# A change to a kernel

A Trainium2 kernel in Tile. Each change is traced through the code before it is run; then its result is given, and at the end why.

## The inputs

From the reference program:

~~~python
D_MODEL = 1024
BATCH = 1
SEQ = 1024
DEPTH = 1
GRID_W = 64
Q_BLOCK = 128
ROPE_THETA = 10000.0
EPS = 1e-6
MLA_HEADS = 8
MLA_NOPE_DIM = 64
MLA_ROPE_DIM = 32
MLA_V_DIM = 64
Q_LORA_RANK = 256
KV_LORA_RANK = 128
GQA_HEADS = 8
GQA_KV_HEADS = 2
GQA_HEAD_DIM = 64
IN_COLS = (Q_LORA_RANK, KV_LORA_RANK, MLA_ROPE_DIM,
           GQA_HEADS * GQA_HEAD_DIM, GQA_KV_HEADS * GQA_HEAD_DIM, GQA_KV_HEADS * GQA_HEAD_DIM)
D_IN = sum(IN_COLS)
MLA_OUT = MLA_HEADS * MLA_V_DIM
GQA_OUT = GQA_HEADS * GQA_HEAD_DIM
D_MIX = MLA_OUT + GQA_OUT
D_FF = 2816
N_MOD = 9
kernel_name = "hybrid_mla_gqa_macaron_adaln_encoder"
_drawn_inputs = setup_inputs
def setup_inputs(seed: int = 0) -> dict:
    key = jax.random.key(seed)
    ks = jax.random.split(key, 24)
    D, L = D_MODEL, DEPTH
    def w(k, shape, fan_in, mult=1.0):
        return jax.random.normal(k, shape, jnp.float32) * (fan_in ** -0.5) * mult
    def gain(k, shape):
        return 1.0 + 0.02 * jax.random.normal(k, shape, jnp.float32)
    return {
        "x": jax.random.normal(ks[0], (BATCH, SEQ, D), jnp.float32),
        "c": jax.random.normal(ks[1], (BATCH, D), jnp.float32),
        "w_ada": w(ks[2], (L, D, N_MOD * D), D, 0.5),
        "b_ada": 0.02 * jax.random.normal(ks[3], (L, N_MOD * D), jnp.float32),
        "g_ffn1": gain(ks[4], (L, D)),
        "w1_gu": w(ks[5], (L, D, 2 * D_FF), D),
        "w1_down": w(ks[6], (L, D_FF, D), D_FF),
        "g_mix": gain(ks[7], (L, D)),
        "w_in": w(ks[8], (L, D, D_IN), D),
        "g_q_lat": gain(ks[9], (L, Q_LORA_RANK)),
        "w_uq": w(ks[10], (L, Q_LORA_RANK, MLA_HEADS * (MLA_NOPE_DIM + MLA_ROPE_DIM)), Q_LORA_RANK),
        "g_kv_lat": gain(ks[11], (L, KV_LORA_RANK)),
        "w_ukv": w(ks[12], (L, KV_LORA_RANK, MLA_HEADS * (MLA_NOPE_DIM + MLA_V_DIM)), KV_LORA_RANK),
        "g_qhead": gain(ks[13], (L, GQA_HEAD_DIM)),
        "g_khead": gain(ks[14], (L, GQA_HEAD_DIM)),
        "g_out_mla": gain(ks[15], (L, MLA_OUT)),
        "g_out_gqa": gain(ks[16], (L, GQA_OUT)),
        "w_out": w(ks[17], (L, D_MIX, D), D_MIX),
        "g_ffn2": gain(ks[18], (L, D)),
        "w2_gu": w(ks[19], (L, D, 2 * D_FF), D),
        "w2_down": w(ks[20], (L, D_FF, D), D_FF),
        "g_final": gain(ks[21], (D,)),
    }
def setup_inputs(seed=0):
    import zlib
    import numpy as np
    out = dict(_drawn_inputs(seed))
    spreads = {}
    factors = {'g_ffn1': 8.0,
     'g_mix': 8.0,
     'g_q_lat': 8.0,
     'g_kv_lat': 8.0,
     'g_qhead': 8.0,
     'g_khead': 8.0,
     'g_out_mla': 64.0,
     'g_out_gqa': 64.0,
     'g_ffn2': 22.379,
     'g_final': 7.561}
    for name, (base, spread) in spreads.items():
        noise = np.random.default_rng([zlib.crc32(name.encode()), seed]).standard_normal(out[name].shape)
        drawn = base * np.exp(spread * noise) if base else spread * noise
        out[name] = __import__('jax').numpy.asarray(drawn.astype(out[name].dtype))
    for name, factor in factors.items():
        out[name] = (out[name] * factor).astype(out[name].dtype)
    return out
~~~

## The kernel

This version passes the check below. Parts that the changes do not touch are left out, as marked.

~~~python
from contextlib import ExitStack
import numpy as np
import concourse.bass as bass
import concourse.tile as tile
from concourse import mybir
from concourse.masks import make_identity
from concourse._compat import with_exitstack
F32 = mybir.dt.float32
BF16 = mybir.dt.bfloat16
F32R = mybir.dt.float32r
AF = mybir.ActivationFunctionType
ALU = mybir.AluOpType
# ... lines 13 to 15 left out
P = 128
D = 1024
S = 1024
KT = D // P
NT = S // P
FF = 2816
NF = FF // P
H = 8
EPS = 1e-6
RING = 9
# ... lines 26 to 32 stand in the diff
    return ap.bitcast(F32)
class Stream:
    def __init__(self, nc, rawp, ring):
        self.nc, self.ring = nc, ring
        self.raw_pools = {"raw": (lambda: rawp.tile([P, 2048], F32, tag="raw", name="raw"), RAWB)}
# ... lines 38 to 40 left out
        self.live = self.freed = 0
        self.hold = self.hold_step = 10 ** 6
        self.raws, self.units = {}, {}
    def add(self, src, steps, raw="raw"):
        for st in steps:
            if isinstance(st, tuple):
                self.where[st[0]] = len(self.specs)
        self.specs.append((src, steps, raw))
    def _dma_ahead(self):
        while self.n_dma < min(self.hold, len(self.specs)):
            srcs, _, kind = self.specs[self.n_dma]
# ... lines 52 to 54 left out
            alloc, bufs = self.raw_pools[kind]
            if self.raw_live.get(kind, 0) + need > bufs:
                return
            for src in srcs if many else [srcs]:
# ... lines 59 to 61 left out
                raw = alloc()
# ... lines 63 to 75 left out
        hi = self.ring.tile([P, 512], F32R, tag="uh", name="uh")
# ... lines 77 to 81 left out
    def _step(self):
        self._dma_ahead()
        src, steps, kind = self.specs[self.i]
        assert self.n_dma > self.i
        raw = self.raws[self.i]
        st = steps[self.j]
# ... lines 88 to 100 left out
    def pump(self, n=2):
        while n and self.i < min(self.hold_step, len(self.specs)):
            if self._next_is_block() and self.live >= RING:
                break
            self._step()
            n -= 1
        self.live -= self.freed
        self.freed = 0
# ... lines 109 to 117 left out
    def upto(self, i):
        while self.i < i:
            assert not (self._next_is_block() and self.live >= RING)
            self._step()
# ... lines 122 to 125 left out
class Background:
    def __init__(self):
        self.gens = []
    def spawn(self, gen):
        self.gens.append(gen)
        return gen
    def step(self):
        for g in list(self.gens):
            if next(g, self) is self:
                self.gens.remove(g)
    def finish(self, *which):
        while any(g in self.gens for g in which) if which else self.gens:
            self.step()
@with_exitstack
def encoder_layer(ctx: ExitStack, tc: tile.TileContext, a: dict, out: bass.AP):
    nc = tc.nc
    const = ctx.enter_context(tc.tile_pool(name="const", bufs=1))
    ring = ctx.enter_context(tc.tile_pool(name="ring", bufs=RING))
    rawp = ctx.enter_context(tc.tile_pool(name="rawp", bufs=RAWB))
    tmp = ctx.enter_context(tc.tile_pool(name="tmp", bufs=6))
    sm = ctx.enter_context(tc.tile_pool(name="sm", bufs=4))
    sp = ctx.enter_context(tc.tile_pool(name="sp", bufs=4))
    dram = ctx.enter_context(tc.tile_pool(name="dram", bufs=1, space=DRAM))
    st = Stream(nc, rawp, ring)
    st.raw_pools["graw"] = (lambda: t2("graw"), 2)
    bg = Background()
# ... lines 152 to 158 left out
    def t4(name, dt=F32):
        pool, bufs = t4pool["p"]
        return pool.tile([P, 1024], dt, tag="t4", name=name, bufs=bufs)
    def t2(name, dt=F32):
        return tmp.tile([P, 512], dt, tag="t2", name=name, bufs=6)
    def small(n, name):
        return sm.tile([P, 16], F32, tag="small", name=name, bufs=18)[:, 0:n]
# ... lines 166 to 169 left out
    def inv_rms(ss, dims, r):
        v = small(ss.shape[1], "v")
        if isinstance(dims, int):
            nc.vector.tensor_scalar(v, ss, 1.0 / dims, EPS, op0=ALU.mult, op1=ALU.add)
        else:
            for i, d in enumerate(dims):
                nc.vector.tensor_scalar(v[:, i:i + 1], ss[:, i:i + 1], 1.0 / d, EPS, op0=ALU.mult, op1=ALU.add)
        nc.gpsimd.tensor_tensor(r, v, neghalf[:, 0:ss.shape[1]], op=ALU.pow)
# ... lines 178 to 180 left out
    ones = const.tile([P, P], F32, name="ones")
# ... lines 182 to 186 left out
    cact = const.tile([P, KT], F32, name="cact")
    xd = dram.tile([S, D], F32, name="xd")
    xd2 = dram.tile([S, D], F32, name="xd2")
    g_d = {nm: dram.tile([P, NF // 2, 512], F32, name=f"g_{nm}") for nm in ("A11", "A12", "A22", "S1", "S2", "S3", "S4")}
    ge_d = dram.tile([NE // 2, P, 512], F32, name="ge_d")
    gd = dram.tile([3, D], F32, name="gd")
# ... lines 193 to 199 left out
    vg_d = dram.tile([2, P, NT, P], F32, name="vg_d")
    modA = [const.tile([P, KT], F32, name=f"modA{i}") for i in range(3)]
    modB = [const.tile([P, KT], F32, name=f"modB{i}") for i in range(3)]
# ... lines 203 to 208 stand in the diff
    def use_banks(kinds):
        banks.update(kinds=kinds, n=0, pair=None)
    def ps2():
        return p2p.tile([P, 1024], F32, tag="ps2", name="ps2")
    def ps1():
        if banks["pair"] is not None:
            p = banks["pair"][:, 512:1024]
            banks["pair"] = None
            return p
        kind = banks["kinds"][banks["n"] % len(banks["kinds"])]
        banks["n"] += 1
        if kind[0] == "2":
            p = ps2()
            if kind == "2":
                banks["pair"] = p
            return p[:, 0:512]
        return (p0p if kind == "0" else p1p).tile([P, 512], F32, tag="ps1", name="ps1")
    use_banks(ALL_BANKS)
# ... lines 227 to 230 left out
    def ada_use(blk, kt):
        def use(raw):
# ... lines 233 to 238 left out
            acc = accs[blk]
# ... lines 240 to 245 left out
        for kt in range(KT):
            ada.add(a["w_ada"][kt * P:(kt + 1) * P, blk * D:(blk + 1) * D], [ada_use(blk, kt)])
    def mod_cols(blk, i, gcol=None):
        yield
        acc = accs.pop(blk)
        p = ps1()
        for m in range(KT):
            nc.tensor.matmul(p[:, m:m + 1], acc[:, m * P:(m + 1) * P], ones[:, 0:1], start=True, stop=True)
        yield
        if gcol is None:
            nc.vector.tensor_copy(modB[i], p[:, 0:KT])
        else:
            nc.vector.scalar_tensor_tensor(out=modA[i], in0=p[:, 0:KT], scalar=1.0,
                                           in1=cols[:, gcol:gcol + KT], op0=ALU.add, op1=ALU.mult)
    def mod_gate(blk, scale, dst):
        yield
        acc = accs.pop(blk)
        for n in range(2):
            ns = slice(n * 512, (n + 1) * 512)
            p = ps1()
            nc.tensor.matmul(p, ones, acc[:, ns], start=True, stop=True)
            g = t2("gtmp")
            nc.scalar.activation(g[0:1], p[0:1], AF.Copy, scale=scale)
            nc.sync.dma_start(gd[dst:dst + 1, ns], g[0:1])
    ada_done = {2: lambda: mod_gate(2, 0.5, 0), 4: lambda: mod_cols(4, 1, C_GM), 3: lambda: mod_cols(3, 1),
# ... lines 271 to 277 stand in the diff
        sumsq(xt, ss)
        yield
        r = small(1, "r")
        inv_rms(ss, D, r)
        yield
        xn = t4("xn")
        nc.vector.tensor_scalar(xn, xt, r, None, op0=ALU.mult)
        yield
        c, q = divmod(t, 4)
        qs = slice(q * P, (q + 1) * P)
        p = [ps1().rearrange("p (k q) -> p k q", k=4) for half in range(2)]
        for k in range(KT):
            nc.tensor.transpose(out=p[k // 4][:, k % 4, :], in_=xn[:, k * P:(k + 1) * P], identity=ident)
        h = hf[c][:, :, qs] if hf else t4("h").rearrange("p (k q) -> p k q", k=KT)
        for k in range(KT):
            nc.scalar.activation(h[:, k, :], p[k // 4][:, k % 4, :], AF.Identity,
                                 scale=modA[i][:, k:k + 1], bias=modB[i][:, k:k + 1])
        if hf:
            return
        yield
# ... lines 298 to 300 left out
        nc.vector.tensor_tensor(dl, h, f32(dh), op=ALU.subtract)
    def alloc_hT(pool):
        hTh = [pool.tile([P, KT, 512], F32R, tag=f"hTh{c}", name=f"hTh{c}") for c in range(2)]
        hTl = [pool.tile([P, KT, 512], F32R, tag=f"hTl{c}", name=f"hTl{c}") for c in range(2)]
        return hTh, hTl
    def gated_add(x, p, gate):
        y = t2("gy")[:, 0:x.shape[1]]
        nc.vector.tensor_tensor(y, p, gate, op=ALU.mult)
        nc.vector.tensor_tensor(x, x, y, op=ALU.add)
    def bcast_row(pool, src, name):
        r = pool.tile([P, src.shape[0]], F32, name=name, bufs=1)
# ... lines 312 to 322 stand in the diff
                tmps[nm] = sp.tile([P, 512], F32, tag="S", name="S")
                get = lambda v: tmps[v] if isinstance(v, str) else raw[:, A[v]]
                eng.tensor_tensor(tmps[nm], get(x), get(y), op=op)
            return f
        def blk(nm, v):
            if isinstance(v, str):
                return ((i, u, nm), None, lambda raw: tmps[v])
            return ((i, u, nm), A[v], None)
        direct = not early
        steps = [comb("S1", nc.gpsimd, 2, 3, ALU.add), comb("S3", nc.gpsimd, 0, 2, ALU.subtract)]
        if direct:
            steps.append(blk("A11", 0))
        steps += [comb("S2", nc.vector, "S1", 0, ALU.subtract), blk("S2", "S2")]
        if direct:
            steps.append(blk("A12", 1))
        steps += [blk("S1", "S1"), blk("S3", "S3"), comb("S4", nc.vector, 1, "S2", ALU.subtract), blk("S4", "S4"),
                  blk("A22", 3)]
        return [(src, steps)]
    gtp = {}
    class GateUp:
        def __init__(self, i):
            self.i, self.Bh, self.Bl = i, {}, {}
            self.c1, self.s, self.bank, self.g = {}, {}, {}, {}
        def alloc(self, pool, names):
            for k2 in range(2):
                for nm in names:
                    h = pool.tile([P, 2, 512], F32R, name=f"{nm}h{k2}")
                    l = pool.tile([P, 2, 512], F32R, name=f"{nm}l{k2}")
                    for e in range(2):
                        self.Bh[nm, 2 * k2 + e] = h[:, e, :]
                        self.Bl[nm, 2 * k2 + e] = l[:, e, :]
# ... lines 354 to 370 stand in the diff
                ks = slice(kk * P, (kk + 1) * P)
                f, l = start and kk == 0, stop and kk == 3
                bh, bl = self.Bh[bn, kk], self.Bl[bn, kk]
                nc.tensor.matmul(p, wh[:, ks], bh, start=f, stop=False, skip_group_check=True)
                nc.tensor.matmul(p, wh[:, ks], bl, start=False, stop=False, skip_group_check=True)
                nc.tensor.matmul(p, wl[:, ks], bh, start=False, stop=l, skip_group_check=True)
            if kks[-1] == 3:
                st.release((self.i, u, wn))
        def keep_p1(self, u):
            self.c1[u] = t2("c1")
            nc.scalar.copy(self.c1[u], self.bank[u])
        def post(self, u, i, c, p, add=None):
            fp, ab = divmod(u, 2)
            if ab == 0:
                s = self.s[fp, i, c] = gtp["s"]()
                if add is not None:
                    nc.vector.tensor_tensor(s, p, add, op=ALU.add)
                nc.scalar.activation(s, p if add is None else s, AF.Silu)
            else:
                s = self.s.pop((fp, i, c))
                g = gtp["g"]()
                if add is not None:
                    nc.vector.tensor_tensor(g, p, add, op=ALU.add)
                nc.vector.tensor_tensor(g, p if add is None else g, s, op=ALU.mult)
                self.g[G_NAME[i, c]] = g
                self.g_out(fp, G_NAME[i, c])
        def g_out(self, fp, nm):
            g = self.g
            def put(nm):
                (nc.sync if nm[0] == "A" else nc.gpsimd).dma_start(g_d[nm][:, fp, :], g[nm])
# ... lines 401 to 404 left out
            if nm != "A21":
                put(nm)
            if nm == "A11":
                comb("S3", "A11", "A21", ALU.subtract)
            if nm == "A22":
                comb("S1", "A21", "A22", ALU.add, "A21")
                comb("S2", "S1", "A11", ALU.subtract, "A11")
                comb("S4", "A12", "S2", ALU.subtract, "A12")
        def early(self, prepare):
# ... lines 414 to 421 stand in the diff
                    for u in (u0, u0 + 1):
                        nm = ("A11", "B11") if qq < 2 else ("A12", "B21")
                        k0 = 2 * (qq % 2)
                        self.prod(self.bank[u], u, *nm, (k0, k0 + 1), qq < 2, True)
                        if qq == 1:
                            self.keep_p1(u)
                    bg.step()
                    st.pump(1)
            for u in range(NE):
                self.post(u, 0, 0, self.bank[u])
# ... lines 432 to 437 stand in the diff
            for u in range(NU):
                early = u < NE
                if early and u % 2:
                    self.g["A21"] = gtp["g"]()
                    nc.sync.dma_start(self.g["A21"], ge_d[u // 2])
                if not early:
                    self.bank[u] = ps1()
                    self.prod(self.bank[u], u, "A11", "B11", K4, True, True)
                    self.keep_p1(u)
                    tick()
                c1 = self.c1.pop(u)
                b = ps1()
                self.prod(b, u, "S2", "T2", K4, True, True)
                u2 = t2("U2")
                nc.vector.tensor_tensor(u2, b, c1, op=ALU.add)
                tick()
                if not early:
# ... lines 455 to 483 left out
    def down_specs(i):
        for j, (an, bn) in enumerate(DOWN):
            for n, (k0, k1) in enumerate(CH):
# ... lines 487 to 493 left out
                steps = []
                for k in range(k0, k1):
                    sl = slice((k - k0) * 512, (k - k0 + 1) * 512)
                    def add(o, x, y, eng, op=ALU.subtract, k=k):
                        def f(raw):
                            at = lambda q: wq_at(q, k, k + 1)
                            if o is None:
                                wq["t"] = sp.tile([P, 512], F32, tag="S", name="S")
                            eng.tensor_tensor(wq["t"] if o is None else at(o), at(x), at(y), op=op)
                        return f
# ... lines 504 to 522 left out
    def down(i, x, gate, finish, before=None):
        acc = {}
# ... lines 525 to 542 left out
        for j, (c, half) in enumerate(((1, 0), (1, 0), (0, 0), (0, 1), (0, 1), (0, 0), (1, 1))):
# ... lines 544 to 554 left out
            for k in range(nk):
                for tt in range(4):
                    mms(s, tt, j, k, start and k == 0, k == KP - 1)
                st.release((i, DOWN[j][0], k), (i, DOWN[j][1], k))
                tick(6)
            if j < 6:
                bg.spawn(drain(acc[s], c, half, j == 5))
        for tt in range(4):
            for k in range(nk, KP):
                mms(0, tt, 6, k, False, k == KP - 1)
            t = 4 + tt
            gated_add(x[t][:, 512:1024], acc[0][tt], gate[:, 512:1024])
            finish(t)
            if tt == 3:
                use_banks(ALL_BANKS)
                for k in range(nk, KP):
                    st.release((i, DOWN[6][0], k), (i, DOWN[6][1], k))
            tick(6)
# ... lines 573 to 586 stand in the diff
        for j in range(2):
# ... lines 588 to 596 stand in the diff
    down_specs(1)
    def units(nm, r, n):
        per = 512 // n
        tot = a[r].shape[1] // n
        st.add(a[r], [((nm, k // per), slice(k * n, min(k + per, tot) * n), None) for k in range(0, tot, per)])
    units("b", "w_in_b", 256)
    for j in range(2):
        st.add(a["w_in_c"][j], [(("c", 4 * j + k), slice(k * 512, (k + 1) * 512), None) for k in range(4)])
    for j in range(2):
        st.add(a["w_in_a"][j], [(("a", 4 * j + k), slice(k * 416, (k + 1) * 416), None) for k in range(4)])
    st.add(a["w_uq_p"], [(("up", 0), slice(0, 512), None)])
    st.add(a["w_uk_uq"], [((nm, k), slice(o, o + 512), None)
                          for nm, k, o in (("uk", 0, 0), ("un", 0, 1024), ("un", 1, 1536), ("uk", 1, 512))])
    hold_o = len(st.specs)
    for c in range(2):
# ... lines 612 to 620 stand in the diff
    down_specs(2)
    T_NAMES = ("B22", "T1", "T2", "T3", "T4")
    G_NAME = {(0, 0): "A21", (1, 0): "A22", (0, 1): "A11", (1, 1): "A12"}
    def gu_pools(es):
        gp = es.enter_context(tc.tile_pool(name="gp", bufs=1))
# ... lines 626 to 629 left out
    rs = ExitStack()
    R1 = rs.enter_context(tc.tile_pool(name="R1", bufs=1, side="right"))
    ffn = GateUp(1)
    ffn.alloc(R1, ("B11", "B21"))
    ss_ = ExitStack()
    hs_ = ExitStack()
# ... lines 636 to 642 stand in the diff
        for t in ts:
            nc.sync.dma_start(x[t], a["x"][t * P:(t + 1) * P, :])
    def start_gen(t):
        ss = small(1, "ss")
        sumsq(x[t], ss)
        yield
        r = small(1, "r")
        inv_rms(ss, D, r)
        yield
        xn = t4("xn")
        nc.vector.tensor_scalar(xn, x[t], r, None, op0=ALU.mult)
        yield
        c, q = divmod(t, 4)
        for half in range(2):
            p = ps1().rearrange("p (k q) -> p k q", k=4)
# ... lines 658 to 660 left out
            nc.scalar.copy(hf[c][:, half * 4:half * 4 + 4, q * P:(q + 1) * P], p)
    rows = t2("rows")[0:NROW, 0:P]
    nc.scalar.dma_start(rows, a["rows"])
    x_loads(range(4))
    pc = ps1()
    nc.tensor.transpose(out=pc[:, 0:NROW], in_=rows, identity=ident[0:NROW, 0:NROW])
# ... lines 667 to 705 stand in the diff
        nc.vector.tensor_copy(modB[0][:, ks], p[:, 0:2])
        nc.vector.scalar_tensor_tensor(out=modA[0][:, ks], in0=p[:, 2:4], scalar=1.0,
                                       in1=cols[:, C_GF1 + 2 * q:C_GF1 + 2 * q + 2], op0=ALU.add, op1=ALU.mult)
# ... lines 709 to 725 stand in the diff
    hs_.close()
    gs = ExitStack()
    gup = gu_pools(gs)
    ada.raw_pools["raw"] = (lambda: gup.tile([P, D], F32, tag="ada", name="ada", bufs=2), 2)
    ada.hold = ada.hold_step = 10 ** 6
    st.hold, st.hold_step = hold_d1 + 2, hold_d1
    ffn.run()
    while ada.i < len(ada.specs):
        ada.pump(1)
    bg.finish()
    gs.close()
    rs.close()
    ds_ = ExitStack()
    dp = ds_.enter_context(tc.tile_pool(name="dp", bufs=1))
    t4pool["p"] = (dp, 4)
    def hT_pools(es, side):
        return [es[c].enter_context(tc.tile_pool(name=f"hT{c}", bufs=2, side=side)) for c in range(2)]
# ... lines 743 to 750 left out
    st.hold = st.hold_step = hold_o
# ... lines 752 to 761 left out
    norms = {}
# ... lines 763 to 766 left out
        norms[t] = bg.spawn(norm_gen(t, x[t], 1, hTh, hTl))
# ... lines 768 to 773 left out
    def in_proj(t, nm, n, last=None):
# ... lines 775 to 807 left out
    for nm, w in (("ct", 64), ("st", 64), ("cp", 32), ("sp", 32)):
# ... lines 809 to 835 left out
    def rope(dst, src, ctab, stab, n, nj):
# ... lines 837 to 844 left out
        for hf in range(2):
            nc.vector.tensor_tensor(wv[:, :, :, hf, :], sv[:, :, :, 1 - hf, :], tv[:, :, :, hf, :], op=ALU.mult)
        pr = t2("rpr")[:, 0:n * w].rearrange("p (h w) -> p h w", h=n)
        nc.vector.tensor_tensor(pr, src, ctab, op=ALU.mult)
        nc.vector.tensor_tensor(dst, pr, sw, op=ALU.add)
    def lat_gen(t, p):
        ts = slice(t * P, (t + 1) * P)
        junk = t2("junkA")
        ss = small(2, "ssA")
        nc.scalar.activation(junk[:, 0:256], p[:, 0:256], AF.Square, accum_out=ss[:, 0:1])
        nc.scalar.activation(junk[:, 256:384], p[:, 256:384], AF.Square, accum_out=ss[:, 1:2])
        nc.vector.tensor_copy(kraw[:, t, :], p[:, 384:416])
        yield
        r = small(2, "rA")
        inv_rms(ss, (256, 128), r)
        yield
        ln = t2("ln")
# ... lines 862 to 867 stand in the diff
        lt = t2("lt")
        for j in range(3):
            gc = gql[:, j:j + 1] if j < 2 else cols[:, C_GKV:C_GKV + 1]
            nc.scalar.activation(lt[:, j * P:(j + 1) * P], pt[:, j * P:(j + 1) * P], AF.Copy, scale=gc)
        yield
        lv = lt[:, 0:384].rearrange("p (j q) -> p j q", j=3)
        nc.vector.tensor_copy(lath[:, :, ts], lv)
        nc.vector.tensor_tensor(latl[:, :, ts], lv, f32(lath[:, :, ts]), op=ALU.subtract)
    def split_store(p, n, dst, late=False):
        hi = sp.tile([P, 512], F32R, tag="S", name="sph")
        lo = sp.tile([P, 512], F32R, tag="S", name="spl")
# ... lines 879 to 914 left out
    def mla_key_gen():
        yield
        rope(krr, kraw, tabs["cp"], tabs["sp"], NT, 8)
        yield
        for c in range(2):
            p = ps1()
# ... lines 921 to 923 left out
            yield
    qg = {}
    def query_gen(t, p):
        junk = t2("junkC")
        nc.scalar.activation(junk, p, AF.Square)
        yield
        ss = small(8, "ssC")
        nc.vector.tensor_reduce(ss, junk.rearrange("p (n w) -> p n w", w=64), axis=AX.X, op=ALU.add)
        r = small(8, "rC")
        inv_rms(ss, 64, r)
        yield
# ... lines 935 to 943 stand in the diff
        if t % 2 == 0:
            qg[0] = zp.tile([P, 4, 256], F32R, tag="qgh", name="qgh")
            qg[1] = zp.tile([P, 4, 256], F32R, tag="qgl", name="qgl")
        sl = slice((t % 2) * P, (t % 2 + 1) * P)
        pv = pq.rearrange("p (j q) -> p j q", j=4)
        nc.scalar.copy(qg[0][:, :, sl], pv)
        nc.vector.tensor_tensor(qg[1][:, :, sl], pv, f32(qg[0][:, :, sl]), op=ALU.subtract)
        if t % 2 == 1:
            cs = slice((t - 1) * P, (t + 1) * P)
            for s in range(2):
                nc.sync.dma_start(qg_d[s].rearrange("j p c -> p j c")[:, :, cs], f32(qg[s]))
    def nope(j, which, c):
        js = slice(j * P, (j + 1) * P)
        cs = slice(c * 512, (c + 1) * 512)
        p = ps1()
# ... lines 959 to 976 left out
            qp_st[0] = rawp.tile([P, 2048], F32R, tag="raw", name="qp").rearrange("p (s j c) -> p s j c", s=2, j=2)
# ... lines 978 to 984 left out
    def q_pe(t):
# ... lines 986 to 988 left out
        for k in range(2):
            ws = slice(k * 256, (k + 1) * 256)
# ... lines 991 to 997 left out
        vt = rawp.tile([P, 2048], F32R, tag="raw", name="vt")[:, 0:1024].rearrange("p (h e) -> p h e", h=H)
# ... lines 999 to 1045 left out
    def at_pool(name, bufs=1):
        return ats.enter_context(tc.tile_pool(name=name, bufs=bufs, side="right"))
# ... lines 1048 to 1098 left out
        po = p1p.tile([P, 512], F32, tag="ps1", name="po")
# ... lines 1100 to 1108 left out
        pr = p1p.tile([P, 512], F32, tag="ps1", name="pr")
# ... lines 1110 to 1128 left out
    for s in range(NQ + LAG + 3):
# ... lines 1130 to 1158 left out
        if 0 <= b < NQ:
            for n in range(2):
                nsl = slice(4 * n, 4 * n + 4)
                nc.vector.tensor_tensor(gr.pl[:, nsl, es], pts[n], f32(gr.ph[:, nsl, es]), op=ALU.subtract)
# ... lines 1163 to 1168 left out
        if s % 2 == 0 or s < FS:
            fill_step()
        if s % 2 or s < FS:
            bg.step()
        st.pump(1)
    assert not groups and not fill
    ats.close()
    ls_.close()
    use_banks(SIX)
    ws = ExitStack()
# ... lines 1179 to 1185 stand in the diff
    gout = t4w.tile([P, D], F32, name="gout", bufs=1)
    nc.sync.dma_start(gout, a["g_out"].partition_broadcast(P))
    gout = gout.rearrange("p (j w) -> p j w", j=8)
    def xw_load(t):
        x[t] = xwp.tile([P, D], F32, tag="xw", name="xw")
        nc.sync.dma_start(x[t], xd[t * P:(t + 1) * P, :])
    def o_gen(t):
        c, tt = divmod(t, 4)
        ss = small(2, "sso")
        junk = t2("junko")
        for n in range(2):
            nc.scalar.activation(junk.rearrange("p (j w) -> p j w", j=4), oall[c][:, 4 * n:4 * n + 4, tt, :], AF.Square,
                                 accum_out=ss[:, n:n + 1])
        yield
        r = small(2, "ro")
        inv_rms(ss, 512, r)
        yield
        on = t4("on").rearrange("p (j w) -> p j w", j=8)
        for n in range(2):
            nsl = slice(4 * n, 4 * n + 4)
# ... lines 1206 to 1213 stand in the diff
                nc.tensor.transpose(out=p[:, k, :], in_=on[:, 4 * n + k, :], identity=ident)
            nsl = slice(4 * n, 4 * n + 4)
# ... lines 1216 to 1225 stand in the diff
    for c in range(2):
        for n in range(4):
            nsl = slice(n * 256, (n + 1) * 256)
            for tt in range(4):
                t = 4 * c + tt
                bg.finish(ogens[t])
                p = ps1()
                for k in range(KT):
                    js = slice((k % 2) * 256, (k % 2 + 1) * 256)
                    uh, ul = st.get(("o", c, n, k // 2))
# ... lines 1236 to 1243 stand in the diff
                    if c == 1 and tt == 0:
                        hf[1] = hT_tile(hps[0], F32).rearrange("p (k q) -> p k q", k=KT)
                    nc.sync.dma_start(xd2[t * P:(t + 1) * P, :], x[t])
                    norms[t] = bg.spawn(norm_gen(t, x[t], 2, hf=hf))
                if tt == 3:
                    st.release(*[("o", c, n, j) for j in range(4)])
# ... lines 1250 to 1275 stand in the diff
    st.hold, st.hold_step = hold_d2 + 2, hold_d2
    ffn.run()
    gs.close()
    rs.close()
    fs = ExitStack()
    hps2 = hT_pools([fs, fs], "left")
    wq_start(2, lambda c: hT_tile(hps2[c], F32), fs.enter_context(tc.tile_pool(name="wq3", bufs=1)))
    dp = fs.enter_context(tc.tile_pool(name="dp2", bufs=1))
    t4pool["p"] = (dp, 3)
    x = [dp.tile([P, D], F32, name=f"z{t}") for t in range(NT)]
    st.hold = st.hold_step = 10 ** 6
# ... lines 1287 to 1290 left out
            nc.sync.dma_start(x[t], xd2[t * P:(t + 1) * P, :])
    x2_load(range(4, 8))
    gfin = dp.tile([P, D], F32, name="gfin")
    def before2(j):
# ... lines 1295 to 1301 stand in the diff
        r = small(1, "r")
        inv_rms(ss, D, r)
        yield
        y = t4("yo")
        nc.vector.scalar_tensor_tensor(out=y, in0=x[t], scalar=r, in1=gfin, op0=ALU.mult, op1=ALU.mult)
        nc.sync.dma_start(out[t * P:(t + 1) * P, :], y)
    down(2, x, gate, lambda t: bg.spawn(final_gen(t)), before2)
    bg.finish()
    fs.close()
def _layout(inp):
    g = {k: np.asarray(v) for k, v in inp.items()}
    o = {"x": g["x"][0], "w_ada": g["w_ada"][0], "b_ada": g["b_ada"][0].reshape(9, D)}
# ... lines 1314 to 1316 left out
    o["b_ada01"] = b.transpose(1, 0, 2).reshape(4, 512)
    w = g["w_ada"][0].reshape(2, 4, P, 9, D)[:, :, :, 0:2].reshape(2, 4, P, 2, 4, 256)
# ... lines 1319 to 1340 left out
    for cn, sn, dim in (("ct", "st", 64), ("cp", "sp", 32)):
# ... lines 1342 to 1348 left out
        for pos in (row, col):
            ang = (pos[:, None] * inv[None, :]).astype(np.float32)
            cc, s_ = np.cos(ang), np.sin(ang)
            cs += [cc, cc]
            sn_ += [-s_, s_]
        for nm, tb in ((cn, cs), (sn, sn_)):
# ... lines 1355 to 1370 left out
~~~

## The check

Each version is built for the chip and then run in the instruction-level simulator with its race detector on. The run must end, and the outputs must be finite and agree with the reference within bounds. A version can fail by a data race, a semaphore race, a deadlock, NaN or inf, wrong values, a read of memory that it has not written, or a refusal by the build. The simulator fills memory that was never written with NaN and refuses most reads of bytes that still belong to an earlier tile. Tile gives a tile its slot at its first write; tiles of one tag take their slots in the order in which the code first writes them, while other ready work may be reordered; a deadlock over slots is found when the kernel is built.

## Change 1, to the kernel above

~~~diff
--- before.py
+++ after.py
@@ -26,7 +26,10 @@
 RAWB = 2
 NE = 4
 TAIL = 3
-FS = 4
+YQ, YQ2, YL = 0, 1, 0
+QB = 1
+BN = 1
+FS = 2
 MLA_SCALE = 96.0 ** -0.5
 GQA_SCALE = 0.125
 def f32(ap):
@@ -203,6 +206,7 @@
     p0p = ctx.enter_context(tc.tile_pool(name="p0", bufs=3, space=PSUM))
     p2p = ctx.enter_context(tc.tile_pool(name="p2", bufs=2, space=PSUM))
     p1p = ctx.enter_context(tc.tile_pool(name="p1", bufs=1, space=PSUM))
+    BUT_ONE = ("0", "0", "0", "2", "2")
     SIX = ("0", "0", "0", "1", "2 low", "2 low")
     ALL_BANKS, PAIRS, SINGLES = ("0", "0", "0", "1", "2", "2"), ("2", "2"), ("0",)
     banks = {}
@@ -271,7 +275,7 @@
                 5: lambda: mod_gate(5, 1.0, 1), 7: lambda: mod_cols(7, 2, C_GF2), 6: lambda: mod_cols(6, 2),
                 8: lambda: mod_gate(8, 0.5, 2)}
     def sumsq(xt, ss):
-        junk = tmp.tile([P, D], BF16, tag="t2", name="junk", bufs=6)
+        junk = tmp.tile([P, D], BF16, tag="t2", name="junk", bufs=6)[:, 0:xt.shape[1]]
         nc.scalar.activation(junk, xt, AF.Square, accum_out=ss)
     def norm_gen(t, xt, i, hTh=None, hTl=None, hf=None):
         ss = small(1, "ss")
@@ -312,11 +316,13 @@
         nc.sync.dma_start(r, src.partition_broadcast(P))
         return r
     NU = NF
+    def first_spec(i, fp):
+        src = a[f"w{i}_gu"][fp, :, :, 0:1024].rearrange("e p c -> p e c")
+        return src, [((i, 2 * fp + e, nm), slice(e * 1024 + o, e * 1024 + o + 512), None)
+                     for nm, o in (("A11", 0), ("A12", 512)) for e in range(2)]
     def unit_specs(i, u, early):
         src = a[f"w{i}_gu"][u // 2, u % 2]
         A = [slice(j * 512, (j + 1) * 512) for j in range(4)]
-        if early == "first":
-            return [(src[:, 0:1024], [((i, u, "A11"), A[0], None), ((i, u, "A12"), A[1], None)])]
         tmps = {}
         def comb(nm, eng, x, y, op):
             def f(raw):
@@ -354,17 +360,19 @@
         def split_b(self, nm, kk, src, eng):
             nc.scalar.copy(self.Bh[nm, kk], src)
             eng.tensor_tensor(self.Bl[nm, kk], src, f32(self.Bh[nm, kk]), op=ALU.subtract)
-        def build(self, hf, kk):
+        def build(self, hf, kk, part):
             b11, b21, b12, b22 = hf[0][:, kk, :], hf[0][:, kk + 4, :], hf[1][:, kk, :], hf[1][:, kk + 4, :]
-            nc.gpsimd.tensor_tensor(b11, b12, b11, op=ALU.subtract)
-            self.split_b("B22", kk, b22, nc.vector)
-            nc.gpsimd.tensor_tensor(b12, b22, b12, op=ALU.subtract)
-            nc.vector.tensor_tensor(b22, b22, b11, op=ALU.subtract)
-            self.split_b("T2", kk, b22, nc.vector)
-            self.split_b("T1", kk, b11, nc.vector)
-            nc.vector.tensor_tensor(b21, b21, b22, op=ALU.subtract)
-            self.split_b("T3", kk, b12, nc.vector)
-            self.split_b("T4", kk, b21, nc.gpsimd)
+            if part == 0:
+                nc.gpsimd.tensor_tensor(b11, b12, b11, op=ALU.subtract)
+                self.split_b("T1", kk, b11, nc.vector)
+                nc.vector.tensor_tensor(b11, b22, b11, op=ALU.subtract)
+                self.split_b("T2", kk, b11, nc.vector)
+            else:
+                nc.gpsimd.tensor_tensor(b12, b22, b12, op=ALU.subtract)
+                self.split_b("T3", kk, b12, nc.vector)
+                self.split_b("B22", kk, b22, nc.gpsimd)
+                nc.vector.tensor_tensor(b21, b21, b11, op=ALU.subtract)
+                self.split_b("T4", kk, b21, nc.gpsimd)
         def prod(self, p, u, wn, bn, kks, start, stop):
             wh, wl = st.get((self.i, u, wn))
             for kk in kks:
@@ -414,8 +422,7 @@
             for u in range(NE):
                 self.bank[u] = ps1()
             for q in range(5):
-                if q < 4:
-                    prepare(q)
+                prepare(q)
                 for u0, qq in ((0, q), (2, q - 1)):
                     if not 0 <= qq < 4:
                         continue
@@ -432,6 +439,30 @@
                 self.bank[u] = None
                 if u % 2:
                     nc.sync.dma_start(ge_d[u // 2], self.g["A21"])
+        def early2(self, prepare):
+            K4 = (0, 1, 2, 3)
+            for u in range(NE):
+                self.bank[u] = ps1()
+                self.prod(self.bank[u], u, "A11", "B11", K4, True, True)
+                self.keep_p1(u)
+                st.pump(2)
+                if u == QB:
+                    builds = prepare()
+                if u >= QB:
+                    for k in range(BN):
+                        next(builds, None)
+                bg.step()
+            for u in range(NE):
+                self.prod(self.bank[u], u, "A12", "B21", K4, False, True)
+                self.post(u, 0, 0, self.bank[u])
+                self.bank[u] = None
+                if u % 2:
+                    nc.sync.dma_start(ge_d[u // 2], self.g["A21"])
+                st.pump(2)
+                for k in range(BN):
+                    next(builds, None)
+            for _ in builds:
+                pass
         def run(self):
             use_banks(SIX)
             K4 = (0, 1, 2, 3)
@@ -573,14 +604,9 @@
     acc01 = {}
     def use01(q, kt):
         def use(raw):
-            e = kt % 4
-            src = raw[:, e * 512:(e + 1) * 512]
-            cc = cact[:, kt:kt + 1]
-            if e == 3:
-                nc.gpsimd.tensor_scalar(acc01[q][2 + kt // 4], src, cc, None, op0=ALU.mult)
-                return
-            ac = acc01[q][e % 2]
-            nc.vector.scalar_tensor_tensor(out=ac, in0=src, scalar=cc, in1=ac, op0=ALU.mult, op1=ALU.add)
+            ac = acc01[q]
+            nc.vector.scalar_tensor_tensor(out=ac, in0=raw[:, kt % 4 * 512:(kt % 4 + 1) * 512], scalar=cact[:, kt:kt + 1],
+                                           in1=ac, op0=ALU.mult, op1=ALU.add)
         return use
     ends01 = []
     for q in range(4):
@@ -588,9 +614,7 @@
             st.add(a["w_ada01"][q, j], [use01(q, 4 * j + e) for e in range(4)], raw="raw01")
         ends01.append(len(st.specs))
         if q < 2:
-            for u in (2 * q, 2 * q + 1):
-                for src, steps in unit_specs(1, u, "first"):
-                    st.add(src, steps)
+            st.add(*first_spec(1, q))
     hold_u0 = len(st.specs) + 1
     gu_specs(1)
     hold_d1 = len(st.specs)
@@ -612,9 +636,8 @@
         for n in range(4):
             st.add(a["w_out_r"][n], [(("o", c, n, j), slice(j * 512, (j + 1) * 512), None) for j in range(4)])
     hold_f2 = len(st.specs)
-    for u in range(NE):
-        for src, steps in unit_specs(2, u, "first"):
-            st.add(src, steps)
+    for fp in range(NE // 2):
+        st.add(*first_spec(2, fp))
     hold_g2 = len(st.specs)
     gu_specs(2)
     hold_d2 = len(st.specs)
@@ -636,7 +659,7 @@
     hfp = hs_.enter_context(tc.tile_pool(name="hfp", bufs=2))
     hf = [hfp.tile([P, KT, 512], F32, tag="oh", name="hf") for c in range(2)]
     xs = ss_.enter_context(tc.tile_pool(name="xs", bufs=1, side="right"))
-    st.raw_pools["raw01"] = (lambda: xs.tile([P, 2048], F32, tag="raw01", name="raw01", bufs=3), 3)
+    st.raw_pools["raw01"] = (lambda: xs.tile([P, 2048], F32, tag="raw01", name="raw01", bufs=4), 4)
     t4pool["p"] = (xs, 2)
     x = [xs.tile([P, D], F32, name=f"x{t}") for t in range(NT)]
     def x_loads(ts):
@@ -667,39 +690,37 @@
     nc.vector.tensor_copy(cols, pc[:, 0:NROW])
     nc.scalar.activation(cact, cols[:, 0:KT], AF.Silu)
     def acc_new(q):
-        acc01[q] = [xs.tile([P, 512], F32, tag=f"acc{j}", name=f"acc{j}", bufs=2) for j in range(2)]
-        for ac in acc01[q]:
-            nc.gpsimd.memset(ac, 0.0)
-        acc01[q] += [xs.tile([P, 512], F32, tag="pp", name="pp", bufs=4) for j in range(2)]
-        nc.scalar.dma_start(acc01[q][0][0:1, :], a["b_ada01"][q:q + 1, :])
+        ac = xs.tile([P, 512], F32, tag="acc", name="acc", bufs=2)
+        nc.gpsimd.memset(ac, 0.0)
+        nc.scalar.dma_start(ac[0:1, :], a["b_ada01"][q:q + 1, :])
+        acc01[q] = ac
+    use_banks(BUT_ONE)
+    modp = p1p.tile([P, 512], F32, tag="ps1", name="modp")
     acc_new(0)
     acc_new(1)
     st.hold, st.hold_step = ends01[-1] + 2, ends01[-1]
     st._dma_ahead()
+    x_loads(range(4, 8))
     for t in range(4):
         bg.spawn(start_gen(t))
         bg.step()
     bg.finish()
     def modulate(c, k):
-        if c == 1:
-            nc.vector.tensor_scalar(hf[c][:, k, :], hf[c][:, k, :], modA[0][:, k:k + 1], modB[0][:, k:k + 1],
-                                    op0=ALU.mult, op1=ALU.add)
-            return
         nc.scalar.activation(hf[c][:, k, :], hf[c][:, k, :], AF.Identity,
                              scale=modA[0][:, k:k + 1], bias=modB[0][:, k:k + 1])
     def prepare1(q):
-        if q == 2:
+        if q == 4:
+            for kk in range(4):
+                ffn.build(hf, kk, 1)
+            return
+        if q == 1:
             for t in range(4, 8):
                 bg.spawn(start_gen(t))
                 bg.step()
-        st.upto(ends01[q] + (2 if q < 2 else 0))
-        if q == 1:
-            x_loads(range(4, 8))
-        p = ps1()
+        st.upto(ends01[q] + (1 if q < 2 else 0))
+        p = modp[:, 4 * q:4 * q + 4]
         for m in range(4):
-            for j, ac in enumerate(acc01[q]):
-                nc.tensor.matmul(p[:, m:m + 1], ac[:, m * P:(m + 1) * P], ones[:, 0:1], start=j == 0,
-                                 stop=j == len(acc01[q]) - 1)
+            nc.tensor.matmul(p[:, m:m + 1], acc01[q][:, m * P:(m + 1) * P], ones[:, 0:1], start=True, stop=True)
         if q < 2:
             acc_new(q + 2)
         ks = slice(2 * q, 2 * q + 2)
@@ -709,17 +730,16 @@
         for k in (2 * q, 2 * q + 1):
             modulate(0, k)
             ffn.split_b("B11" if k < 4 else "B21", k % 4, hf[0][:, k, :], nc.vector)
-        if q == 2:
+        if q == 3:
             bg.finish()
             ss_.close()
             R2.append(rs.enter_context(tc.tile_pool(name="R2", bufs=1, side="right")))
             ffn.alloc(R2[0], T_NAMES)
             st.hold, st.hold_step = hold_u0 + 1, hold_u0
-        if q >= 2:
-            for kk in (2 * q - 4, 2 * q - 3):
+            for kk in range(4):
                 modulate(1, kk)
                 modulate(1, kk + 4)
-                ffn.build(hf, kk)
+                ffn.build(hf, kk, 0)
     R2 = []
     gtp["s"], gtp["g"] = lambda: t2("es"), lambda: t2("eg")
     ffn.early(prepare1)
@@ -862,6 +882,8 @@
         nc.vector.tensor_scalar(ln[:, 0:256], p[:, 0:256], r[:, 0:1], None, op0=ALU.mult)
         nc.scalar.activation(ln[:, 256:384], p[:, 256:384], AF.Copy, scale=r[:, 1:2])
         yield
+        if YL:
+            yield
         pt = ps1()
         for j in range(3):
             nc.tensor.transpose(out=pt[:, j * P:(j + 1) * P], in_=ln[:, j * P:(j + 1) * P], identity=ident)
@@ -935,9 +957,13 @@
         qn = t2("qn").rearrange("p (h w) -> p h w", w=64)
         nc.vector.tensor_tensor(qn, p.rearrange("p (h w) -> p h w", w=64),
                                 r.unsqueeze(2).broadcast_to([P, 8, 64]), op=ALU.mult)
+        if YQ:
+            yield
         qr = t2("qr")
         rope(qr.rearrange("p (h w) -> p h w", w=64), qn, cq[:, t:t + 1, :], sq_[:, t:t + 1, :], 8, 16)
         yield
+        if YQ2:
+            yield
         pq = ps1()
         for j in range(4):
             nc.tensor.transpose(out=pq[:, j * P:(j + 1) * P], in_=qr[:, j * P:(j + 1) * P], identity=ident)
@@ -1179,7 +1205,9 @@
     wt = ExitStack()
     t4w = wt.enter_context(tc.tile_pool(name="t4w", bufs=3, side="right"))
     t4pool["p"] = (t4w, 3)
-    oTp = ws.enter_context(tc.tile_pool(name="oTp", bufs=6, side="right"))
+    oA = ExitStack()
+    oTpA = oA.enter_context(tc.tile_pool(name="oTpA", bufs=3))
+    oTp = ws.enter_context(tc.tile_pool(name="oTp", bufs=5, side="right"))
     xwp = ws.enter_context(tc.tile_pool(name="xwp", bufs=6, side="right"))
     oT, x, hf = {}, {}, {}
     gate = bcast_row(t4w, gd[1], "gate")
@@ -1206,8 +1234,9 @@
             nc.vector.scalar_tensor_tensor(out=on[:, nsl], in0=oall[c][:, nsl, tt, :], scalar=r[:, n:n + 1],
                                            in1=gout[:, nsl], op0=ALU.mult, op1=ALU.mult)
         yield
-        oh = oTp.tile([P, KT, P], F32R, tag="oth", name="oth")
-        ol = oTp.tile([P, KT, P], F32R, tag="otl", name="otl")
+        pool = oTpA if t < 3 else oTp
+        oh = pool.tile([P, KT, P], F32R, tag="oth", name="oth")
+        ol = pool.tile([P, KT, P], F32R, tag="otl", name="otl")
         for n in range(2):
             p = ps1().rearrange("p (k q) -> p k q", k=4)
             for k in range(4):
@@ -1216,10 +1245,15 @@
             nc.scalar.copy(oh[:, nsl, :], p)
             nc.vector.tensor_tensor(ol[:, nsl, :], p, f32(oh[:, nsl, :]), op=ALU.subtract)
         oT[t] = (oh, ol)
+    rs = ExitStack()
+    def b_gen():
+        for k in range(KT):
+            ffn.split_b("B11" if k < 4 else "B21", k % 4, hf[0][:, k, :], nc.vector)
+            yield
     ogens = {}
     for t in range(6):
         xw_load(t)
-    for t in range(6):
+    for t in range(5):
         ogens[t] = bg.spawn(o_gen(t))
         bg.step()
     norms = {}
@@ -1236,8 +1270,8 @@
                     mm3(p[:, 0:256], oT[t][0][:, k, :], oT[t][1][:, k, :], uh[:, js], ul[:, js], k == 0, k == KT - 1)
                 gated_add(x[t][:, nsl], p[:, 0:256], gate[:, nsl])
                 if n == 3:
-                    if c == 0 and tt < 2:
-                        ogens[6 + tt] = bg.spawn(o_gen(6 + tt))
+                    if c == 0 and tt < 3:
+                        ogens[5 + tt] = bg.spawn(o_gen(5 + tt))
                     if c == 0 and tt == 0:
                         bg.finish(*[ogens[j] for j in range(4)])
                         hf[0] = hT_tile(hps[0], F32).rearrange("p (k q) -> p k q", k=KT)
@@ -1250,26 +1284,29 @@
                 if c == 1 and n == 0 and tt < 2:
                     bg.finish(norms[tt])
                     xw_load(6 + tt)
+                if c == 1 and n == 0 and tt == 3:
+                    bg.finish(*[norms[t] for t in range(4)])
+                    oA.close()
+                    ffn = GateUp(2)
+                    ffn.alloc(rs.enter_context(tc.tile_pool(name="R1b", bufs=1)), ("B11", "B21"))
+                    bg.spawn(b_gen())
                 if c == 1 and n == 3:
                     st.hold, st.hold_step = hold_g2 + 1, hold_g2
                 tick()
-    bg.finish(*[norms[t] for t in range(4)])
-    rs = ExitStack()
-    ffn = GateUp(2)
-    ws.close()
-    R1 = rs.enter_context(tc.tile_pool(name="R1b", bufs=1))
-    ffn.alloc(R1, ("B11", "B21"))
-    def prepare2(q):
-        for k in (2 * q, 2 * q + 1):
-            ffn.split_b("B11" if k < 4 else "B21", k % 4, hf[0][:, k, :], nc.vector)
+    def prepare2():
+        bg.finish()
+        ws.close()
+        wt.close()
+        ffn.alloc(rs.enter_context(tc.tile_pool(name="R2b", bufs=1)), T_NAMES)
+        def builds():
+            for part in range(2):
+                for kk in range(4):
+                    ffn.build(hf, kk, part)
+                    yield
+        return builds()
     gtp["s"], gtp["g"] = lambda: t2("es"), lambda: t2("eg")
-    ffn.early(prepare2)
-    bg.finish()
-    wt.close()
-    R2 = rs.enter_context(tc.tile_pool(name="R2b", bufs=1))
-    ffn.alloc(R2, T_NAMES)
-    for kk in range(4):
-        ffn.build(hf, kk)
+    use_banks(ALL_BANKS)
+    ffn.early2(prepare2)
     hs[0].close()
     gs = ExitStack()
     gu_pools(gs)
@@ -1295,7 +1332,31 @@
         if j == 1:
             x2_load(range(4))
             nc.sync.dma_start(gfin, a["g_final"].partition_broadcast(P))
+        if j == 4:
+            for t in range(4, 8):
+                bg.spawn(first_half_gen(t))
+    first = {}
+    def first_half_gen(t):
+        ss = first[t] = small(2, "ss2")
+        sumsq(x[t][:, 0:512], ss[:, 0:1])
+        nc.gpsimd.tensor_tensor(x[t][:, 0:512], x[t][:, 0:512], gfin[:, 0:512], op=ALU.mult)
+        yield
     def final_gen(t):
+        if t >= 4:
+            ss = first[t]
+            sumsq(x[t][:, 512:1024], ss[:, 1:2])
+            v = small(1, "v")
+            nc.vector.tensor_tensor(v, ss[:, 0:1], ss[:, 1:2], op=ALU.add)
+            r = small(1, "r")
+            inv_rms(v, D, r)
+            y = t4("yo")
+            nc.vector.scalar_tensor_tensor(out=y[:, 512:1024], in0=x[t][:, 512:1024], scalar=r, in1=gfin[:, 512:1024],
+                                           op0=ALU.mult, op1=ALU.mult)
+            nc.scalar.activation(y[:, 0:512], x[t][:, 0:512], AF.Copy, scale=r)
+            nc.sync.dma_start(out[t * P:(t + 1) * P, 0:512], y[:, 0:512])
+            nc.sync.dma_start(out[t * P:(t + 1) * P, 512:1024], y[:, 512:1024])
+            yield
+            return
         ss = small(1, "ss")
         sumsq(x[t], ss)
         yield
~~~

### Trace

1. Hunks in order.
- Constants: `YQ, YQ2, YL = 0, 1, 0`, `QB = 1`, `BN = 1`, `FS` 4→2.
- `BUT_ONE`: bank rotation without p1p.
- `sumsq`: junk sliced to the input width.
- `first_spec`: one raw tile holds A11/A12 of two units.
- `build` split into parts 0 and 1; T2 is now formed in `b11`.
- `early`: `prepare(4)` is called; new `early2`.
- `use01`: one accumulator per q, VectorE only.
- Spec lists use `first_spec`; `raw01` bufs 3→4.
- `acc_new` one tile; `modp` in p1p; `x_loads(4..8)` earlier; `prepare1` reordered; pool close moves to q==3.
- Extra yields in `lat_gen` (off) and `query_gen` (`YQ2` on).
- `oTpA` (3 slots, left), `oTp` 6→5; `ogens` 5+3; `b_gen`, R1b opened inside the loop; `prepare2` returns a generator.
- `first_half_gen` at `j == 4`; split `final_gen` for t≥4.

2. `build` algebra. Old: T1=b12−b11, T3=b22−b12, T2=b22−T1, T4=b21−T2, B22=b22. New part 0: `b11`=T1, split, then `b11`=b22−T1=T2. Part 1: `b12`=b22−b12 with `b12` untouched so far, B22 from the unmodified `b22`, `b21`−`b11`=b21−T2. The values are equal. B11/B21 are split from `hf[0]` before any build: in `prepare1` the k=6,7 split precedes the q==3 block, and `prepare2` starts with `bg.finish()`, which drains `b_gen`.

3. `first_spec`. src shape [p, 2, 1024] is 2048 floats, the raw tile size. Slices: (u0,A11) 0:512, (u1,A11) 1024:1536, (u0,A12) 512:1024, (u1,A12) 1536:2048, which match the e-major layout. The lines of `_dma_ahead` that shape the raw view for a 3-D source are left out.

4. Stream indices. q=0 specs: 0,1 ada, ends01[0]=2, first_spec at 2. q=1: 3,4, ends=5, first_spec at 5. ends[2]=8, ends[3]=10. `upto(ends+1)` for q<2 gives 3 and 6, each just past its first_spec. Live blocks are 4 after q=0 and 8 after q=1, below RING 9. The assert holds, and A11 of units 0,1 is released at q=1. `hold_u0` = len+1 keeps its form.

5. `acc` tag, bufs 2. acc(2) is created after the matmuls reading acc(0) are written, so its memset waits only on earlier code. Could `st.pump(1)` run `use01(2)` before `acc01[2]` exists? `acc_new(2)` runs in prepare(0), when the stream stands at index 3; specs 6,7 come after prepare(1). Closed. Bias enters once through partition 0, and all 8 kt accumulate.

6. `modp`. Columns 4q..4q+3, each written by `start=True, stop=True`. The Trainium skill, "PSUM — Partial Sum Buffer", says a first matmul clears bits, not data, so earlier columns stay readable, and nothing accumulates here. Is p1p requested while `modp` lives? `BUT_ONE` has no "1". The four `early` banks are long-lived and come from the rotation. Calls before them under `BUT_ONE`: start_gen 0–3, 8 calls: 0,0,0,2lo,2hi,2lo,2hi,0, so n=6. `early` then takes kinds[1]="0", kinds[2]="0", kinds[3]="2" low, its high half. Held: two p0p slots, one p2p pair; n=9.

7. start_gen 4–7 at q==1, 8 more calls: kinds[4]="2" lo/hi uses the free p2p slot; then 0,0,0 rotate through the single free p0p slot; then 2 lo/hi again, then 2 lo. Each tile is released by its scalar copy, which depends on nothing held. All x4–7 loads were issued earlier. A leftover `pair` is cleared by `use_banks(SIX)` in `run`. No slot cycle.

8. SBUF at start. xs: raw01 +8 KiB, accumulators 4×2+4×2=16 KiB → 4 KiB: smaller. R2 is now opened at q==3, after `ss_.close()`; acc01[3] was read just before, and `upto(ends[3])` consumed all raw01 specs. Products of `early` need only B11/B21.

9. t2 pressure in `early`: four `c1` tiles are kept, leaving 2 of 6. `sumsq` junk of start_gen 4–7 now lands around q=1, short-lived. The post steps are unchanged. In `early2`: four c1, then post(0) takes `s`, post(1) takes `g` (6 live). `g_out` with "A21" issues no put; `s` is released after the multiply. post(2) takes the freed `s` slot. post(3) needs `g`'s slot, freed after the `ge_d[0]` DMA written before it. Closed, provided no background generator takes t2 after u=1: `bg.finish()` runs with two c1 live.

10. `early2` accumulation. A11·B11 with start, copy to c1, later A12·B21 with `start` False on the same bank. The four banks come from `ps1()` under `ALL_BANKS`: 0,0,0,1, each its own tile. But norm generators still run in `bg.step()` at u=0 and in `prepare()` at u=1, and each takes two `ps1()`. Order: bank0="0"; a step may take "0","0"; bank1="1"; then 2,2 pairs, then "0"s. Held at most bank0 in p0p and bank1 in p1p while norms run; norms reach "1" again only after a full rotation. Remaining norms are at most 5–7 (norm 7 spawned last; four steps to finish, `tick` steps some): at most about 6 calls. From n=2 (both banks taken first): 0, 1 would hit p1p only if bank1 was "1", but then bank1 is kinds[1]="0". If bank1 is kinds[3], the next calls are 2lo,2hi,2lo,2hi,0,0: p1p is not revisited before bank2, bank3. Bank3 could be "1" only after seven intervening calls including bank2, i.e. three norms plus one earlier. The body of `tick` is left out; with one step per tt, norms 4,5 are done, so the count stays short of that.

11. Left-side pool order: `oTpA` opens; `oA.close()`, then R1b opens. `oTp` serves t=3..7, five tiles in five slots. `ogens[5..7]` spawn at c=0,n=3, before use at c=1. The opening of `hps` is left out; R1b (16 KiB×... two names, 16 KiB... 2×2×2×4 KiB=32 KiB) now coexists with `ws`: oTpA 24 KiB freed, oTp 40 versus 48. Peak moves +16 KiB in the first part and +24 KiB later against the old 48; the total cannot be formed.

12. `first_half_gen` at j==4. Halves (c=1, half 0) are products j=0,1, drained in the background. j=6 writes half 1 of c=1. Is x[4..7][:,0:512] final by j==4? Other drains have (0,0),(0,1),(0,1),(0,0); the drain body is left out, and the flag `j == 5` may add a second destination. On the printed tuple nothing after j=1 names (1,0). In this Winograd form the shared sums stay in `acc`, one drain per product, and (1,1) is the only entry for its quadrant, finished inline. Sumsq reads before the GpSimd multiply; Tile orders them.

13. `first[t]` uses tag small, bufs 18: four long-lived slots, the rest rotate, since slots come from a free pool. The final sum uses D, and `gfin` is applied once to each half. `Copy` with pointer scale already appears in `lat_gen` with `r[:, 1:2]`, SBUF operands legal.

14. `YQ2` holds `qr` one step longer among six t2 slots; later allocations wait on a transpose written later only if six are live; the spawning loop is left out. `FS=2` only delays fill steps, guarded by the assert.

15. Weighing. No printed line yields a certain fault. Possible ones are SBUF space in step 11, slot deadlock in steps 10 and 14, and a late write to the first half in step 12. The riskiest new access is the in-place scaling of `x[t][:, 0:512]`, closed by the tuple `((1, 0), (1, 0), (0, 0), ...)`. The version is expected to pass.

Verdict before the run: it passes the check (chance of passing: 62 in 100).

### Result

The version passed the check.

## Why change 1 passed

A near version deadlocked:

~~~text
DeadlockException: Deadlock detected!
Tile ps1_475 (needed by I-476, InstMatmult from kernel.py::689) is waiting for a slot of tag 'ps1' (without tag= or offset=, a tile's tag is its name) of pool 'p1' (bufs=1); all of that tag's slots are held by ps1_263.
Tile ps2_481 (needed by I-482, InstMatmult from kernel.py::689) is waiting for a slot of tag 'ps2' (without tag= or offset=, a tile's tag is its name) of pool 'p2' (bufs=2); all of that tag's slots are held by ps2_264, ps2_265.
Tile xn_504 (needed by I-505, InstTensorScalarPtr from kernel.py::682) is waiting for a slot of tag 't4' of pool 'xs' (bufs=2); all of that tag's slots are held by xn_445, xn_487.
[cut]
~~~

From that version to this one (the hunks that bear on the fault; 8 others are left out):

~~~diff
--- before.py
+++ after.py
@@ -208,4 +207,5 @@
     p2p = ctx.enter_context(tc.tile_pool(name="p2", bufs=2, space=PSUM))
     p1p = ctx.enter_context(tc.tile_pool(name="p1", bufs=1, space=PSUM))
+    BUT_ONE = ("0", "0", "0", "2", "2")
     SIX = ("0", "0", "0", "1", "2 low", "2 low")
     ALL_BANKS, PAIRS, SINGLES = ("0", "0", "0", "1", "2", "2"), ("2", "2"), ("0",)
@@ -605,18 +605,12 @@
     def use01(q, kt):
         def use(raw):
-            src = raw[:, kt % 4 * 512:(kt % 4 + 1) * 512]
-            cc = cact[:, kt:kt + 1]
-            ac, p = acc01[q]
-            if kt in DIRECT:
-                for m in range(4):
-                    nc.tensor.matmul(p[:, m:m + 1], src[:, m * P:(m + 1) * P], cc, start=kt == DIRECT[0], stop=False,
-                                     skip_group_check=True)
-            else:
-                nc.vector.scalar_tensor_tensor(out=ac, in0=src, scalar=cc, in1=ac, op0=ALU.mult, op1=ALU.add)
+            ac = acc01[q]
+            nc.vector.scalar_tensor_tensor(out=ac, in0=raw[:, kt % 4 * 512:(kt % 4 + 1) * 512], scalar=cact[:, kt:kt + 1],
+                                           in1=ac, op0=ALU.mult, op1=ALU.add)
         return use
     ends01 = []
     for q in range(4):
         for j in range(2):
-            st.add(a["w_ada01"][q, j], [use01(q, 4 * j + e) for e in (3, 0, 1, 2)], raw="raw01")
+            st.add(a["w_ada01"][q, j], [use01(q, 4 * j + e) for e in range(4)], raw="raw01")
         ends01.append(len(st.specs))
         if q < 2:
@@ -700,5 +694,7 @@
         nc.gpsimd.memset(ac, 0.0)
         nc.scalar.dma_start(ac[0:1, :], a["b_ada01"][q:q + 1, :])
-        acc01[q] = ac, ps1()
+        acc01[q] = ac
+    use_banks(BUT_ONE)
+    modp = p1p.tile([P, 512], F32, tag="ps1", name="modp")
     acc_new(0)
     acc_new(1)
@@ -722,13 +714,12 @@
                 ffn.build(hf, kk, 1)
             return
-        if q == 2:
+        if q == 1:
             for t in range(4, 8):
                 bg.spawn(start_gen(t))
                 bg.step()
         st.upto(ends01[q] + (1 if q < 2 else 0))
-        ac, p = acc01[q]
+        p = modp[:, 4 * q:4 * q + 4]
         for m in range(4):
-            nc.tensor.matmul(p[:, m:m + 1], ac[:, m * P:(m + 1) * P], ones[:, 0:1], start=False, stop=True,
-                             skip_group_check=True)
+            nc.tensor.matmul(p[:, m:m + 1], acc01[q][:, m * P:(m + 1) * P], ones[:, 0:1], start=True, stop=True)
         if q < 2:
             acc_new(q + 2)
@@ -740,5 +731,5 @@
             modulate(0, k)
             ffn.split_b("B11" if k < 4 else "B21", k % 4, hf[0][:, k, :], nc.vector)
-        if q == 2:
+        if q == 3:
             bg.finish()
             ss_.close()
~~~

The four `self.bank[u] = ps1()` tiles of `early` live until `post`, while `start_gen(4..7)` takes eight more `ps1()` tiles from the same rotation. `use_banks(BUT_ONE)` resets the count and drops kind "1". After eight start calls n=6, so the held banks are two p0p slots and one p2p pair. One slot of each pool stays free, and `modp` alone holds p1p.

The near version kept `ALL_BANKS`, and `acc01[q] = ac, ps1()` added calls. Counting the printed calls (`pc`, two `acc_new`, eight start calls) gives n=9. The held banks become "1", a pair and a low half: all of p1 and p2, which fits holders ps1_263, ps2_264 and ps2_265. There `start_gen(5)` draws "1" and "2", likely ps1_475 and ps2_481, and xn_504 finds both `t4` slots held.

The message is cut, so the closing link is likely, not shown. The "0" tile of `start_gen(7)` is written, under `bg.finish()` at `q == 2`, before the PSUM tile of `acc01[3]`. That tile feeds the last B21 split, which the held banks need before `post`.

The slot counts come from the code and the message; the write order within a tag is the check's rule. The kernel before the change held only one p2p slot by the same count. The chip: not run.

The trace in hindsight. Steps 6 and 7 decided it; n=6, n=9 and the eight later kinds recount correctly. Step 15 ranked the scaling of `x[t][:, 0:512]` as riskiest, but the near run failed on the banks of steps 6 and 7.

Step 14 is false in "`FS=2` only delays fill steps": it drops `fill_step()` at s=3 and also `bg.step()` at s=2. Step 10 is false in "with one step per tt, norms 4,5 are done": on that premise norm 5, spawned at tt=1, has had three of its four steps when the loop ends, and its two `ps1()` calls fall in `early2` after bank 0. Norms 6 and 7 then add four calls, so banks 2 and 3 are still of kind "0".

Steps 3, 10, 11, 12 and 14 rested on left-out lines (`_dma_ahead`, `tick`, `hps`, `drain`, the spawning loop); "the shared sums stay in `acc`" was a guess. The pass settles space, the slots in `early2` and `query_gen`, and the first half being final at `j == 4`, for the build and the simulator.

To carry over. When a change adds, removes or moves a `ps1()` call ahead of long-lived accumulators drawn from a bank rotation, recount which pool slots those accumulators hold. Then check that every tile written before their release, and every later tile of the same tag that they depend on, can still get a slot.
